# A change to a kernel

A Trainium2 kernel in Tile. Each change is traced through the code before it is run; then its result is given, and at the end why.

## The inputs

From the reference program:

~~~python
D_MODEL = 1024
BATCH = 1
SEQ = 256
DEPTH = 4
GRID_W = 64
CTX_LEN = 256
N_MIXERS = 3
N_HG = (DEPTH + 2) // 3
N_RW = (DEPTH + 1) // 3
N_MLA = DEPTH // 3
NORM_EPS = 1e-6
D_FF = 2816
FFN_CONV_W = 3
HG_HEADS = 8
HG_DK = D_MODEL // HG_HEADS
HG_DV = D_MODEL // HG_HEADS
HG_CHUNK = 64
RW_HEAD = 64
RW_HEADS = D_MODEL // RW_HEAD
RW_DECAY_LORA = 64
RW_AAA_LORA = 64
RW_GATE_LORA = 160
RW_LN_EPS = 64e-5
MLA_HEADS = 16
MLA_NOPE = 64
MLA_ROPE = 32
MLA_V = 64
MLA_Q_LORA = 256
MLA_KV_LORA = 256
MLA_SCALE = (MLA_NOPE + MLA_ROPE) ** -0.5
ROPE_BASE = 10000.0
Q_BLOCK = 128
kernel_name = 'hybrid_hgrn2_rwkv7_mla_prefix_trunk'
_first_inputs = setup_inputs
_narrow_inputs = setup_inputs
~~~

The reference program's inputs, by name, type and shape:

~~~text
x: float32 [1, 256, 1024]
c: float32 [1, 1024]
ctx: float32 [1, 256, 1024]
c_ctx: float32 [1024]
w_mod: float32 [4, 1024, 6144]
b_mod: float32 [4, 6144]
norm1: float32 [4, 1024]
norm2: float32 [4, 1024]
ffn_w_in: float32 [4, 1024, 5632]
ffn_conv: float32 [4, 3, 2816]
ffn_conv_b: float32 [4, 2816]
ffn_w_out: float32 [4, 2816, 1024]
hg_w_in: float32 [2, 1024, 5120]
hg_lb: float32 [2, 2, 1024]
hg_norm: float32 [2, 128]
hg_w_o: float32 [2, 1024, 1024]
rw_mu: float32 [1, 6, 1024]
rw_w_rkv: float32 [1, 3, 1024, 1024]
rw_w0: float32 [1, 2, 1024]
rw_w1: float32 [1, 2, 1024, 64]
rw_w2: float32 [1, 2, 64, 1024]
rw_a0: float32 [1, 2, 1024]
rw_a1: float32 [1, 2, 1024, 64]
rw_a2: float32 [1, 2, 64, 1024]
rw_g1: float32 [1, 1024, 160]
rw_g2: float32 [1, 160, 1024]
rw_k_k: float32 [1, 1024]
rw_k_a: float32 [1, 1024]
rw_r_k: float32 [1, 16, 64]
rw_ln_w: float32 [1, 1024]
rw_ln_b: float32 [1, 1024]
rw_w_o: float32 [1, 1024, 1024]
mla_w_dqkv: float32 [1, 1024, 544]
mla_q_norm: float32 [1, 256]
mla_kv_norm: float32 [1, 256]
mla_w_uq: float32 [1, 256, 1536]
mla_w_ukv: float32 [1, 256, 2048]
mla_w_o: float32 [1, 1024, 1024]
norm_f: float32 [1024]
~~~

## The kernel

This version passes the check below. Parts that the changes do not touch are left out, as marked.

~~~python
import math
from contextlib import ExitStack, nullcontext
import numpy as np
import concourse.bass as bass
import concourse.tile as tile
from concourse import mybir
from concourse.masks import make_identity
F32 = mybir.dt.float32
F32R = mybir.dt.float32r
AF = mybir.ActivationFunctionType
ALU = mybir.AluOpType
PSUM = bass.MemoryType.PSUM
P = 128
D = 1024
KT = D // P
NT = 512
CTX = 256
DEPTH = 4
DFF = 2816
FB = DFF // P
EPS = 1e-6
HG_MM = 3
HG_TR = 1
# ... lines 24 to 36 stand in the diff
RP_L = (1, 3, 5, 7)
RP_T2 = 5
RW_T2 = 6
RW_TAG = {"t": "ax", "s": "ax", "g": "ax", "m": "ax", "r": "ax"}
RW_N = {"ax": 4, "w": 2, "y": 1}
RW_STAGE = 112.9
RW_B = 1
RW_W = 1
RW_BO = 2
RW_VT = 1
# ... lines 47 to 52 stand in the diff
          ("DVE", "PE"): 0.2, ("DVE", "DVE"): 0.127, ("DVE", "Act"): 0.13, ("DVE", "Pool"): 0.1, ("DVE", "SP"): 1.3,
          ("Act", "PE"): 0.26, ("Act", "DVE"): 0.2, ("Act", "Act"): 0.143, ("Act", "Pool"): 0.2, ("Act", "SP"): 1.3,
          ("Pool", "PE"): 0.26, ("Pool", "DVE"): 0.2, ("Pool", "Act"): 0.2, ("Pool", "Pool"): 0, ("Pool", "SP"): 1.3,
          ("SP", "PE"): 0, ("SP", "DVE"): 0, ("SP", "Act"): 0, ("SP", "Pool"): 0, ("SP", "SP"): 0}
RW_COST = {"end": 0.01, "vload": (0.73, 1.2), "vhigh": 0.52, "vlow": 0.6, "vmm": (2.62, 0.0, 6144), "vkeep": 0.48, "vout": (0.73, 1.2),
# ... lines 58 to 60 left out
           "gather": (2.3, 1.0), "ones": 0.04, "iout": (5.3, 1.5), "pair": (1.07, 0.0, 256), "keepw": 0.4, "corner": 0.63, "bturn": 0.34,
# ... lines 62 to 106 left out
SEGS = [(0, 256), (256, 512)]
# ... lines 108 to 116 left out
    def tile(self, ring):
        return {"ring": ring, "left": 0, "end": 0.0}
    def add(self, engine, name, fn, deps=(), takes=(), uses=(), tag=None, cost=None):
# ... lines 120 to 130 left out
        free, live, ready, order = {}, {r: [] for r in self.rings}, [], []
# ... lines 132 to 198 left out
class Trunk:
    def __init__(self, tc, stack, a):
# ... lines 201 to 204 left out
        self.cst = stack.enter_context(tc.tile_pool(name="cst", bufs=1, reuse_waits="tile"))
        self.dr = stack.enter_context(tc.tile_pool(name="dr", bufs=2, space=bass.MemoryType.DRAM, reuse_waits="tile"))
# ... lines 207 to 213 stand in the diff
        self.pax = st.enter_context(self.tc.tile_pool(name="pax", bufs=ax, space=PSUM, reuse_waits="tile"))
    def psmm(self):
        return self.pmm.tile([P, NT], F32, tag="mm", name="mm")
    def psax(self, tag="ax", bufs=None):
        return self.pax.tile([P, NT], F32, tag=tag, name=tag, bufs=bufs)
    def consts(self):
        nc = self.nc
        self.ident = self.cst.tile([P, P], F32, name="ident")
        make_identity(nc, self.ident)
        self.ones = self.cst.tile([P, 2], F32, name="ones")
# ... lines 224 to 233 left out
        self.xT = [self.cst.tile([P, NT], F32, name=f"xT{k}") for k in range(KT)]
# ... lines 235 to 301 left out
        steps = self.mod(l, raw, psum1)
        for _ in range(5):
# ... lines 304 to 308 left out
        self.sc = self.cst.tile([P, KT, 32], F32, name="sc")
# ... lines 310 to 312 left out
    def mod_tiles(self, l):
        m = self.md.tile([P, 48, 2], F32, tag="mod", name="mod")
        g1 = self.md.tile([P, 16, 2], F32, tag="g1", name="g1")
        self.mods[l] = (m, g1)
    def mod_part(self, l, g, pt):
        nc = self.nc
        m, g1 = self.mods[l]
# ... lines 320 to 331 left out
    def mod(self, l, raw, psum=None):
        nc = self.nc
        psum = psum or self.psax
        self.mod_tiles(l)
        for g in range(3):
            ps = psum()
            for k in range(KT):
                if k % 2 == 0:
                    yield
                for i in range(4):
                    t = raw()
                    c0 = (4 * g + i) * NT
# ... lines 344 to 352 left out
    def mod_in_pool(self, l, st, bufs):
        mp = st.enter_context(self.tc.tile_pool(name="mp", bufs=bufs, reuse_waits="tile"))
        return self.mod(l, lambda: mp.tile([P, NT], F32, tag="mraw", name="mraw"))
    def split(self, pool, src, tag, eng_lo=None, n=NT):
        nc = self.nc
        hi = pool.tile([P, NT], F32R, tag=tag, name=tag + "h")
        lo = pool.tile([P, NT], F32R, tag=tag, name=tag + "l")
        nc.scalar.copy(hi, src)
        (eng_lo or nc.vector).tensor_tensor(out=lo, in0=src, in1=hi.bitcast(F32), op=ALU.subtract)
# ... lines 362 to 368 stand in the diff
            f = t.rearrange("p a b -> p (a b)")[:, :nk * nc_]
            return f.rearrange("p (a b) -> p a b", b=nc_)
        r, h, w = v(raw), v(hi), v(lo)
        nc.sync.dma_start(out=r, in_=ap)
        nc.scalar.copy(h, r)
        nc.vector.tensor_tensor(out=w, in0=r, in1=h.bitcast(F32), op=ALU.subtract)
        return h, w
    def presplit(self, st):
        nc, a = self.nc, self.a
        pool = st.enter_context(self.tc.tile_pool(name="pre", bufs=2, reuse_waits="tile"))
        self.pre = {}
        for n, w in (("k", a["rw_w_rkv"][0, 1]), ("r", a["rw_w_rkv"][0, 0]), ("v", a["rw_w_rkv"][0, 2]), ("o", a["rw_w_o"][0])):
            self.pre[n] = self.dr.tile([P, 2, KT, D], F32, tag=f"pre{n}", name=f"pre{n}", bufs=1)
            for k in range(KT):
                for c in (slice(0, NT), slice(NT, D)):
                    raw = pool.tile([P, NT], F32, tag="praw", name="praw", bufs=1)
# ... lines 385 to 392 left out
    def mm3(self, ps, wh, wl, xh, xl, start, stop):
        nc = self.nc
        nc.tensor.matmul(ps, lhsT=wh, rhs=xh, start=start, stop=False)
        nc.tensor.matmul(ps, lhsT=wh, rhs=xl, start=False, stop=False)
        nc.tensor.matmul(ps, lhsT=wl, rhs=xh, start=False, stop=stop)
    def dense2(self, wap, c0, k0, xs, sl):
        v = wap.rearrange("(k p) n -> p k n", p=P)
        nk = len(xs)
        ps = [self.psmm(), self.psmm()]
        for ks in range(0, nk, 4):
            ke = min(ks + 4, nk)
            wh, wl = self.weights(v[:, k0 + ks:k0 + ke, c0:c0 + 256], ke - ks, 256)
            for k in range(ks, ke):
                for b in range(2):
                    self.mm3(ps[b][:, sl], wh[:, k - ks, b * P:(b + 1) * P], wl[:, k - ks, b * P:(b + 1) * P],
                             xs[k][0][:, sl], xs[k][1][:, sl], k == 0, k == nk - 1)
        return ps
    def dense1(self, wap, c0, k0, xs, sl):
        v = wap.rearrange("(k p) n -> p k n", p=P)
        nk = len(xs)
        ps = self.psmm()
        wh, wl = self.weights(v[:, k0:k0 + nk, c0:c0 + P], nk, P)
# ... lines 415 to 417 left out
    def rsqrt(self, src, shape, scale, eps):
        nc = self.nc
        v, r, t = (self.sm.tile(shape, F32, tag=f"rs{i}{shape[1]}", name=f"rs{i}") for i in range(3))
        nc.vector.tensor_scalar(out=v, in0=src, scalar1=scale, scalar2=eps, op0=ALU.mult, op1=ALU.add)
        nc.scalar.activation(r, v, AF.Ln)
        nc.scalar.activation(r, r, AF.Exp, scale=-0.5)
        nc.vector.tensor_tensor(out=t, in0=r, in1=r, op=ALU.mult)
        nc.vector.scalar_tensor_tensor(out=t, in0=t, scalar=-0.5, in1=v, op0=ALU.mult, op1=ALU.mult)
        nc.vector.scalar_tensor_tensor(out=r, in0=t, scalar=1.5, in1=r, op0=ALU.add, op1=ALU.mult)
        return r
    def table(self, name="natural_log_exp_and_others"):
        self.tc.keep_in_program_order(self.nc.scalar.preload_act_table_set(name))
    def rstd(self, src, n, scale, eps, segtiles, ps=("ax", None), t2=("t2", None)):
        nc = self.nc
        st = self.psax(*ps)
        lo, hi = segtiles[0] * P, (segtiles[-1] + 1) * P
        sqs = []
        for k, t in enumerate(src):
            sq = self.t2(*t2)
            nc.scalar.activation(sq[:, lo:hi], t[:, lo:hi], AF.Square)
            if len(src) == 8 and k not in (0, 4, 7):
                acc = sqs[-1]
                (nc.gpsimd if k < 4 else nc.vector).tensor_tensor(out=acc[:, lo:hi], in0=acc[:, lo:hi], in1=sq[:, lo:hi], op=ALU.add)
            else:
                sqs.append(sq)
        for k, sq in enumerate(sqs):
            for j in segtiles:
                nc.tensor.matmul(st[:, j:j + 1], lhsT=sq[:, j * P:(j + 1) * P], rhs=self.ones[:, 0:1],
                                 start=(k == 0 and j == segtiles[0]),
                                 stop=(k == len(sqs) - 1 and j == segtiles[-1]))
        j0, j1 = segtiles[0], segtiles[-1] + 1
        rr = self.rsqrt(st[:, j0:j1], [P, j1 - j0], scale, eps)
        bc = self.psax(*ps)
        for j in segtiles:
            nc.tensor.transpose(bc[:, j * P:(j + 1) * P], rr[:, j - j0:j - j0 + 1].to_broadcast([P, P]), self.ident)
        return bc
    def norm_mod(self, l, w, segs, pool, tag, tiles=None, ps=("ax", None)):
        nc = self.nc
        self.table()
        m, g1 = self.mods[l]
        toks = [j for s in segs for j in (2 * s, 2 * s + 1)]
        bc = self.rstd(self.xT, D, 1.0 / D, EPS, toks, ps)
        out = []
        for k in range(KT):
            xn = self.t2()
            if tiles is not None:
                nc.vector.tensor_tensor(out=xn, in0=self.xT[k], in1=bc, op=ALU.mult)
                for s in segs:
                    sl = slice(*SEGS[s])
                    nc.scalar.activation(tiles[k][:, sl], xn[:, sl], AF.Identity, scale=g1[:, 8 * w + k, s:s + 1], bias=m[:, 24 * w + k, s:s + 1])
                out.append(tiles[k])
                continue
            hi = pool.tile([P, NT], F32R, tag=tag, name=tag + "h")
            lo = pool.tile([P, NT], F32R, tag=tag, name=tag + "l")
            for s in segs:
                sl = slice(*SEGS[s])
                sh = m[:, 24 * w + k, s:s + 1]
                nc.vector.scalar_tensor_tensor(out=xn[:, sl], in0=self.xT[k][:, sl], scalar=g1[:, 8 * w + k, s:s + 1],
                                               in1=bc[:, sl], op0=ALU.mult, op1=ALU.mult)
                nc.scalar.activation(hi[:, sl], xn[:, sl], AF.Identity, bias=sh)
                nc.vector.scalar_tensor_tensor(out=lo[:, sl], in0=xn[:, sl], scalar=sh, in1=hi[:, sl].bitcast(F32),
# ... lines 479 to 484 stand in the diff
        nc = self.nc
        m, _ = self.mods[l]
        for s in segs:
            sl = slice(*SEGS[s])
            nc.vector.scalar_tensor_tensor(out=self.xT[n][:, sl], in0=ps[:, sl], scalar=m[:, which * 8 + n, s:s + 1],
                                           in1=self.xT[n][:, sl], op0=ALU.mult, op1=ALU.add)
# ... lines 491 to 512 left out
    def sigm(self, src, sl, t2=("t2", None)):
# ... lines 514 to 518 left out
    def silu(self, src, sl, t2=("t2", None)):
        nc = self.nc
        l = self.sigm(src, sl, t2)
        nc.scalar.activation(l[:, sl], l[:, sl], AF.Exp, scale=-1.0)
        nc.vector.tensor_tensor(out=l[:, sl], in0=l[:, sl], in1=src[:, sl], op=ALU.mult)
        return l
    def hgrn(self, l, j, segs, start=None):
        nc, a = self.nc, self.a
        sl = slice(SEGS[segs[0]][0], SEGS[segs[-1]][1])
        allt = slice(0, NT)
# ... lines 529 to 535 stand in the diff
            self.tp = st.enter_context(self.tc.tile_pool(name="ht", bufs=HG_T2, reuse_waits="tile"))
            sp = st.enter_context(self.tc.tile_pool(name="hs", bufs=16, reuse_waits="tile"))
            it = [hp.tile([P, D], F32, name=f"it{q}") for q in range(4)]
            nxt = iter(()) if start is None else self.start(
# ... lines 540 to 548 stand in the diff
                    for k in range(2):
                        for q in range(4):
                            ts = slice(q * P, (q + 1) * P)
                            hh, hl = h[k0 + k]
                            first, last = k0 + k == 0, k0 + k == KT - 1
                            nc.tensor.matmul(ps[q], lhsT=hh[:, ts], rhs=wh[:, k], start=first, stop=False)
                            nc.tensor.matmul(ps[q], lhsT=hh[:, ts], rhs=wl[:, k], start=False, stop=False)
                            nc.tensor.matmul(ps[q], lhsT=hl[:, ts], rhs=wh[:, k], start=False, stop=last)
                for q in range(4):
                    nc.scalar.copy(it[q][:, n0:n0 + NT], ps[q])
# ... lines 559 to 569 left out
            def gates(hd):
                q = self.silu(self.dense1(W, hd * P, 0, h, sl), sl)
                kf, lf = [], []
                for d in range(2):
# ... lines 574 to 578 left out
                    if j > 0:
# ... lines 580 to 582 left out
                        nc.scalar.activation(L, L, AF.Ln, scale=om, bias=lb)
# ... lines 584 to 586 left out
            os_ = []
            pre = gates(0)
            for hd in range(8):
                cur = pre
                if hd < 7:
                    pre = gates(hd + 1)
# ... lines 593 to 605 stand in the diff
        nc.scalar.activation(t[:, sl], o[:, sl], AF.Identity, scale=self.col("hg_norm", j))
        nc.vector.tensor_tensor(out=t[:, sl], in0=t[:, sl], in1=g[:, sl], op=ALU.mult)
        bc = self.rstd([o], P, 1.0 / P, EPS, list(range(sl.start // P, 4)), ("rd", HG_RD), ("rd", 4))
        nc.vector.tensor_tensor(out=t[:, sl], in0=t[:, sl], in1=bc[:, sl], op=ALU.mult)
        hi = pool.tile([P, NT], F32R, tag="oh", name="oh", bufs=16)
        lo = pool.tile([P, NT], F32R, tag="oh", name="ol", bufs=16)
        nc.scalar.copy(hi[:, sl], t[:, sl])
        nc.vector.tensor_tensor(out=lo[:, sl], in0=t[:, sl], in1=hi[:, sl].bitcast(F32), op=ALU.subtract)
        return hi, lo
    def hg_prep(self, j, q, kk, lf, sp, c_lo):
# ... lines 616 to 618 left out
        for d in range(2):
# ... lines 620 to 622 left out
            src = lf[d]
# ... lines 624 to 654 left out
    def hg_scan(self, hd, pre, it, att_m, am_bd, sp, c_lo):
        nc = self.nc
        qe, pe, kT, kq = pre
        nb = 4 - c_lo // 2
# ... lines 659 to 691 left out
        S = [{}, {}]
        orders = [list(range(8)), [3, 2, 1, 0, 7, 6, 5, 4]]
        for d in range(2):
            cur = None
            od = orders[d]
            for i, c in enumerate(od[:-1]):
# ... lines 698 to 702 left out
                new = sp.tile([P, P], F32, tag="S", name="S")
# ... lines 704 to 708 left out
                S[d][od[i + 1]] = new
        o = self.psax("at", HG_AT)
        ops = []
        for blk in range(c_lo // 2, 4):
            ops.append((2 * blk, it[blk][:, hs], am[:, blk, :]))
        for d in range(2):
            for c in range(c_lo, 8):
                if c in S[d]:
                    ops.append((c, S[d][c], qe[d][:, c * 64:c * 64 + 64]))
# ... lines 718 to 723 stand in the diff
        with ExitStack() as st:
            rk = st.enter_context(tc.tile_pool(name="rk", bufs=1, side="right", reuse_waits="tile"))
            r, k, v, x = (self.dr.tile([KT, P, NT], F32, tag=f"rw{n}", name=f"rw{n}", bufs=1) for n in "rkvx")
            xg = [[rk.tile([P, NT], F32R, name=f"xg{d}{i}") for i in range(2)] for d in range(2)]
            so = [rk.tile([P if i < 2 else 96, NT], F32R, name=f"so{i}") for i in range(3)]
            wg = self.dr.tile([P, 8, D], F32, tag="wg", name="wg", bufs=1)
            wo = self.dr.tile([P, 3, D], F32, tag="wo", name="wo", bufs=1)
# ... lines 731 to 748 left out
            with tc.tile_pool(name="zp", bufs=1, reuse_waits="tile") as zp:
# ... lines 750 to 755 left out
            sv = st.enter_context(ExitStack())
            pv = sv.enter_context(tc.tile_pool(name="pv", bufs=16, reuse_waits="tile"))
            with ExitStack() as s1:
                xv = self.rw_project(l, s1, pv, r, k, xg, so, wg, wo, rn, sel, hone)
            with ExitStack() as s2:
                self.rw_scan(l, s2, sv, zd, rows_of, xv, r, k, v, x, xg, so, wg, wo, rn, sel, half, kc, hone)
    def rw_project(self, l, st, pv, r, k, xg, so, wg, wo, rn, sel, hone):
        nc, a, tc = self.nc, self.a, self.tc
        self.open_w(st)
# ... lines 765 to 771 stand in the diff
            h3, d3 = (t.rearrange("p (s t) -> p s t", t=256) for t in (h[i], d))
            if i in RP_D:
# ... lines 774 to 777 left out
                continue
# ... lines 779 to 783 left out
        sl = slice(0, NT)
        def mix(j):
            xs = []
# ... lines 787 to 792 left out
        def two(n, k0, n0):
            _, hi, lo = (t.rearrange("p (a b) -> p a b", b=NT) if t is not None else t for t in self.wtiles(False))
# ... lines 795 to 797 left out
        def dense4(name, xs, done, nxt):
            for n0 in range(0, D, NT):
# ... lines 800 to 802 left out
                for k0 in range(0, KT, 2):
                    wh, wl = two(name, k0, n0)
# ... lines 805 to 812 left out
        def lora(ap, m, xs):
            raw, hi, lo = self.wtiles()
# ... lines 815 to 852 left out
        xs = mix(1)
        ps = lora(both(a["rw_w1"][0]), P, xs)
# ... lines 855 to 867 left out
        xs = dense4("k", mix(2), done_k, 4)
# ... lines 869 to 877 left out
        ps = self.psax()
# ... lines 879 to 882 left out
        ps = lora(both(a["rw_a1"][0]), P, xs)
# ... lines 884 to 886 left out
        xs = mix(5)
# ... lines 888 to 903 left out
        g1 = a["rw_g1"][0].rearrange("(k p) n -> p k n", p=P)
        ps = lora([(0, P, g1[:, :, :P])], P, xs)
        t = self.t2("kp", 6)
        nc.scalar.activation(t, ps, AF.Tanh, scale=0.5)
# ... lines 908 to 910 left out
        ps = lora([(32 * i, 32, g1[:, :, P:]) for i in range(3)], 96, xs)
# ... lines 912 to 917 left out
    def rw_scan(self, l, st, sv, zd, rows_of, xv, dr_, dk, dv, dx, xg, so, wg, wo, rn, sel, half, kc, hone):
# ... lines 919 to 923 left out
        tp = st.enter_context(tc.tile_pool(name="st", bufs=RW_T2, side="right", reuse_waits="tile"))
        bp = st.enter_context(tc.tile_pool(name="sb", bufs=4, side="right", reuse_waits="tile"))
        sp = st.enter_context(tc.tile_pool(name="ss", bufs=4, side="right", reuse_waits="tile"))
        c1 = st.enter_context(tc.tile_pool(name="sc", bufs=1, side="right", reuse_waits="tile"))
        vp = sv.enter_context(tc.tile_pool(name="vp", bufs=2, reuse_waits="tile"))
        late = {}
        def lp():
            if not late:
                sv.close()
                late["p"] = st.enter_context(tc.tile_pool(name="sl", bufs=2, reuse_waits="tile"))
# ... lines 934 to 958 left out
            x = tp.tile([P, NT], F32, tag="t2", name="t2")[:, :P]
# ... lines 960 to 969 left out
        def t2():
            return tp.tile([P, NT], F32, tag="t2", name="t2")
# ... lines 972 to 982 left out
        J = [{} for _ in range(8)]
# ... lines 984 to 990 left out
        def scaled(n, res):
# ... lines 992 to 1010 left out
                    nc.tensor.matmul(g["bc"][:, halves[s]], lhsT=sel[:, 2 * (p0 + s):2 * (p0 + s) + 2].rearrange("p a b -> p (a b)"), rhs=rn[:, ts], start=True, stop=True)
# ... lines 1012 to 1041 left out
            def x(d, i):
                if not i:
                    res[d]["X"] = bp.tile([P, 8, 2, 64], F32, tag="X", name="X")
                X = res[d]["X"]
# ... lines 1046 to 1063 left out
                t = g["ks"] = res[0]["bo"] = lp().tile([P, NT], F32, tag="bo", name="bo", bufs=RW_BO)
# ... lines 1065 to 1086 left out
            t, kk = tile_of(S), tile_of("t2")
# ... lines 1088 to 1092 left out
                    t, e[d, i] = tile_of(S), tile_of("t2")
# ... lines 1094 to 1105 left out
                kas[d] = tile_of("t2")
# ... lines 1107 to 1119 left out
            kh = tile_of("t2")
            j["khigh"] = job("Act", "high", khigh, [j["rk"]], [kh], [ks])
            kl = tile_of("t2")
# ... lines 1123 to 1125 left out
        def products(n, res):
            g, j = {}, J[n]
            def product(d, c0):
# ... lines 1129 to 1132 left out
                X, B = res[d]["X"], Bs[d][n % RW_B]
# ... lines 1134 to 1192 left out
                    res[d]["S"] = lp().tile([P, 8, 2, 64], F32, tag="S", name="S", bufs=2)
# ... lines 1194 to 1197 left out
                    nc.gpsimd.tensor_copy(res[d]["S"][HR[h], 0:8:4, h], late["fin"][HR[h], d, p0:p0 + 2])
# ... lines 1199 to 1210 left out
            def step(t):
                x, m = res[0]["inv"], 15 - t
                w = sp.tile([P, 64], F32, tag="itmp", name="itmp", bufs=2)[:, :t * m].rearrange("p (s c) -> p s c", c=m)
                nc.vector.tensor_tensor(out=w, in0=x[:, :t, t:t + 1].to_broadcast([P, t, m]), in1=x[:, t:t + 1, t + 1:].to_broadcast([P, t, m]), op=ALU.mult)
                nc.vector.tensor_tensor(out=x[:, :t, t + 1:], in0=x[:, :t, t + 1:], in1=w, op=ALU.add)
# ... lines 1216 to 1327 left out
                sc = g["sc", d] = lp().tile([P, 2, 64], F32, tag=f"sc{d}", name="sc", bufs=1)
# ... lines 1329 to 1374 left out
                            nc.vector.scalar_tensor_tensor(out=o, in0=src, scalar=pc[q, i:i + 1], in1=g["sc", d][q, s], op0=ALU.mult, op1=ALU.add)
# ... lines 1376 to 1436 left out
                nc.gpsimd.tensor_tensor(out=g["sl"], in0=g["sq"], in1=g["sh"].bitcast(F32), op=ALU.subtract)
# ... lines 1438 to 1467 left out
                g["hi"] = lp().tile([P, NT], F32R, tag="oh", name="oh", bufs=1)
                nc.scalar.copy(g["hi"], g["t"])
            def low():
                g["lo"] = lp().tile([P, NT], F32R, tag="ol", name="ol", bufs=1)
                nc.gpsimd.tensor_tensor(out=g["lo"], in0=g["t"], in1=g["hi"].bitcast(F32), op=ALU.subtract)
# ... lines 1473 to 1484 left out
                    late["acc"] = lp().tile([P, 4, NT], F32, tag="acc", name="acc", bufs=1)
# ... lines 1486 to 1542 left out
                t = tile_of("t2")
# ... lines 1544 to 1578 left out
        def modulation(layers):
# ... lines 1580 to 1583 left out
                t = g["raw", u] = sp.tile([P, 4, 256], F32, tag="mraw", name="mraw", bufs=1)
# ... lines 1585 to 1591 left out
                    nc.tensor.matmul(g["ps"][32 * c:32 * c + 32, halves[f]], lhsT=self.sc[:, k, :], rhs=g["raw", u][:, c], start=k == 0 and f == 0,
                                     stop=k == KT - 1 and f == 1, tile_position=(0, 32 * c))
            def keep():
# ... lines 1595 to 1606 left out
                t = tile_of("mraw")
# ... lines 1608 to 1631 left out
    def perm_split(self, hi, lo, raw, base, dst, nk):
        nc = self.nc
        def v(t, c, b):
            return t[:, :, c:c + 32].rearrange("p k (a b i) -> p k a b i", a=2, b=2)[:, :, :, b, :]
        for b in range(2):
# ... lines 1637 to 1643 stand in the diff
        sl = slice(0, NT)
# ... lines 1645 to 1651 stand in the diff
            sp = st.enter_context(self.tc.tile_pool(name="ms", bufs=8, reuse_waits="tile"))
            rope = hp.tile([P, NT], F32, name="rope")
# ... lines 1654 to 1663 stand in the diff
                    t = self.t2()
                    nc.scalar.activation(t, ps[b], AF.Identity, scale=self.col(nm, b))
                    nc.vector.tensor_tensor(out=t, in0=t, in1=bc, op=ALU.mult)
                    xs.append(self.split(ap2(hp, 8), t, "lat"))
                lat.append(xs)
            cq, ckv = lat
            raw, hi, lo = self.wtiles()
            r3 = raw[:, :KT * 96].rearrange("p (k c) -> p k c", c=96)
# ... lines 1672 to 1689 left out
            def group(h0):
                raw, qh, ql = self.wtiles()
# ... lines 1692 to 1697 left out
                wh, wl = self.weights(ukv[:, :, h0 * P:h0 * P + 512], 2, 512)
                for q in range(4):
                    ps = self.psax("pt", ML_PT)
                    ts = slice(q * P, (q + 1) * P)
                    for k in range(2):
# ... lines 1703 to 1705 left out
                        nc.tensor.matmul(o3, lhsT=xh[:, ts], rhs=v[0], start=k == 0, stop=False)
                        nc.tensor.matmul(o3, lhsT=xh[:, ts], rhs=v[1], start=False, stop=False)
                        nc.tensor.matmul(o3, lhsT=xl[:, ts], rhs=v[0], start=False, stop=k == 1)
                    (nc.vector.tensor_copy if q % 2 else nc.scalar.copy)(vt[q][:, h0 * 64:h0 * 64 + 256], ps[:, :256])
                return h4, l4, wh, wl
            def probs(hd, w):
                h4, l4, wh, wl = w
                i = hd % 4
# ... lines 1714 to 1720 stand in the diff
                    self.mm3(ps, wh[:, k, i * P:(i + 1) * P], wl[:, k, i * P:(i + 1) * P], ckv[k][0], ckv[k][1], k == 0, k == 1)
                key = kt[hd % 4]
                nc.scalar.copy(key[:64], ps[:64])
                pb = []
                for q in range(4):
                    n = CTX if q < 2 else NT
                    sc = self.psax("sc", ML_SC)
                    nc.tensor.matmul(sc[:, :n], lhsT=q_s[:, q * P:(q + 1) * P], rhs=key[:, :n], start=True, stop=True)
# ... lines 1729 to 1735 stand in the diff
                    nc.vector.tensor_scalar(out=p[:, :n], in0=p[:, :n], scalar1=sm, scalar2=None, op0=ALU.mult)
                    pb.append(p)
                return pb
            def turned(pb):
                pt = []
                for kk in range(3):
                    ps = self.psax("pt", ML_PT)
# ... lines 1743 to 1749 left out
            def attended(hd, pts):
# ... lines 1751 to 1759 left out
                return self.split(ap2(hp, 16), t, "h")
            os_, pbs, pts = [], [], []
            for hd in range(16 + ML_LAG):
# ... lines 1763 to 1766 left out
                d = hd - ML_LAG
                if d >= 0:
# ... lines 1769 to 1776 stand in the diff
        n = ns * 256
        conv = self.off["ffn_conv"] + l * 3 * FB
        cb = self.off["ffn_conv_b"] + l * FB
        def seg3(t):
            return t[:, sl].rearrange("p (s t) -> p s t", t=256)
# ... lines 1782 to 1792 stand in the diff
            for j0, j1 in ((0, 12), (12, 22)):
                us = []
# ... lines 1795 to 1801 stand in the diff
                        c = self.t2()
                        nc.scalar.activation(c[:, sl], pa[b][:, sl], AF.Identity, bias=self.prm[:, cb + j + b:cb + j + b + 1], scale=w[1])
                        c3, p3 = seg3(c), seg3(pa[b])
# ... lines 1805 to 1807 left out
                        nc.scalar.activation(s[:, sl], c[:, sl], AF.Silu)
                        ss.append(s)
# ... lines 1810 to 1823 stand in the diff
    def final(self):
        nc = self.nc
        out = self.a["out"]
# ... lines 1827 to 1834 stand in the diff
                nc.vector.scalar_tensor_tensor(out=xn[:, CTX:], in0=self.xT[k][:, CTX:], scalar=self.col("norm_f", k), in1=bc[:, CTX:],
                                               op0=ALU.mult, op1=ALU.mult)
                for j in range(2):
                    ps = self.psax()
                    nc.tensor.transpose(ps[:, :P], xn[:, CTX + j * P:CTX + (j + 1) * P], self.ident)
# ... lines 1840 to 1842 left out
class ap2:
    def __init__(self, pool, bufs):
        self.pool, self.bufs = pool, bufs
    def tile(self, shape, dt, tag, name):
        return self.pool.tile(shape, dt, tag=tag, name=name, bufs=self.bufs)
# ... lines 1848 to 1862 left out
    return {"rope": t, "sel": sel}
def trunk(tc, **a):
# ... lines 1865 to 1879 stand in the diff
_INS = ["x", "c", "ctx", "c_ctx", "w_mod", "b_mod", "norm1", "norm2", "ffn_w_in", "ffn_conv", "ffn_conv_b", "ffn_w_out", "hg_w_in",
        "hg_lb", "hg_norm", "hg_w_o", "rw_mu", "rw_w_rkv", "rw_w0", "rw_w1", "rw_w2", "rw_a0", "rw_a1", "rw_a2", "rw_g1", "rw_g2",
        "rw_k_k", "rw_k_a", "rw_r_k", "rw_ln_w", "rw_ln_b", "rw_w_o", "mla_w_dqkv", "mla_q_norm", "mla_kv_norm", "mla_w_uq",
        "mla_w_ukv", "mla_w_o", "norm_f"]
# ... lines 1884 to 1891 left out
    for name, table in extra().items():
# ... lines 1893 to 1900 left out
~~~

## The check

Each version is built for the chip and then run in the instruction-level simulator with its race detector on. The run must end, and the outputs must be finite and agree with the reference within bounds. A version can fail by a data race, a semaphore race, a deadlock, NaN or inf, wrong values, a read of memory that it has not written, or a refusal by the build. The simulator fills memory that was never written with NaN and refuses most reads of bytes that still belong to an earlier tile. Tile gives a tile its slot at its first write; tiles of one tag take their slots in the order in which the code first writes them, while other ready work may be reordered; a deadlock over slots is found when the kernel is built.

## Change 1, to the kernel above

~~~diff
--- before.py
+++ after.py
@@ -24,13 +24,12 @@
 HG_AT = 1
 HG_S = 2
 HG_RD = 1
-HG_T2 = 14
+HG_T2 = 12
 HG_A = 6
 ML_MM = 4
 ML_SC = 2
 ML_PT = 1
 ML_O = 1
-ML_P = 10
 ML_LAG = 1
 RP_X = 32
 RP_D = (2, 4, 6)
@@ -47,6 +46,7 @@
 RW_RO = 3
 RW_G2 = 1
 RW_OW = 2
+FF_U = 32
 RW_VW = 2
 RW_M = 40
 RW_LAT = {("PE", "PE"): 0, ("PE", "DVE"): 0.2, ("PE", "Act"): 0.2, ("PE", "Pool"): 0.2, ("PE", "SP"): 1.3,
@@ -207,7 +207,8 @@
         self.md = stack.enter_context(tc.tile_pool(name="md", bufs=4, reuse_waits="tile"))
         self.sm = stack.enter_context(tc.tile_pool(name="sm", bufs=2, reuse_waits="tile"))
         self.mods = {}
-    def open_w(self, st):
+    def open_w(self, st, raw=4):
+        self.wraw = raw
         self.wp = st.enter_context(self.tc.tile_pool(name="wp", bufs=3, reuse_waits="tile"))
     def open_ps(self, st, mm=4, ax=4):
         self.pmm = st.enter_context(self.tc.tile_pool(name="pmm", bufs=mm, space=PSUM, reuse_waits="tile"))
@@ -362,7 +363,7 @@
         return hi, lo
     def weights(self, ap, nk, nc_):
         nc = self.nc
-        raw = self.wp.tile([P, 4, 256], F32, tag="wraw", name="wraw", bufs=4)
+        raw = self.wp.tile([P, 4, 256], F32, tag="wraw", name="wraw", bufs=self.wraw)
         hi = self.wp.tile([P, 4, 256], F32R, tag="whi", name="whi")
         lo = self.wp.tile([P, 4, 256], F32R, tag="wlo", name="wlo")
         def v(t):
@@ -479,6 +480,112 @@
                                                op0=ALU.add, op1=ALU.subtract)
             out.append((hi, lo))
         return out
+    def open_n(self, st):
+        self.nq = st.enter_context(self.tc.tile_pool(name="nq", bufs=1, reuse_waits="tile"))
+        self.tail = None
+    def settle(self, l, which, n, src, segs, last):
+        nc = self.nc
+        m, _ = self.mods[l]
+        sl = slice(SEGS[segs[0]][0], SEGS[segs[-1]][1])
+        x = self.xT[n]
+        for s in segs:
+            q = slice(*SEGS[s])
+            nc.vector.scalar_tensor_tensor(out=x[:, q], in0=src(s), scalar=m[:, which * 8 + n, s:s + 1], in1=x[:, q], op0=ALU.mult, op1=ALU.add)
+        if n == 0 and "acc" not in self.sq:
+            self.sq["acc"] = self.nq.tile([P, NT], F32, tag="acc", name="acc", bufs=1)
+        if n == 0:
+            nc.scalar.activation(self.sq["acc"][:, sl], x[:, sl], AF.Square)
+            return
+        if last:
+            if n not in self.sq:
+                self.sq[n] = self.nq.tile([P, NT], F32, tag="sq", name="sq", bufs=2)
+            nc.scalar.activation(self.sq[n][:, sl], x[:, sl], AF.Square)
+            return
+        if len(segs) == 1:
+            t = self.nq.tile([P, 256], F32, tag="xn", name="xn", bufs=2)
+        else:
+            t = self.nq.tile([P, NT], F32, tag="sq", name="sq", bufs=2)
+        nc.scalar.activation(t, x[:, sl], AF.Square)
+        a = self.sq["acc"]
+        nc.vector.tensor_tensor(out=a[:, sl], in0=a[:, sl], in1=t, op=ALU.add)
+    def norm_stat(self, segs, psum):
+        nc = self.nc
+        toks = [j for s in segs for j in (2 * s, 2 * s + 1)]
+        st = psum()
+        for i, (k, sq) in enumerate(self.sq.items()):
+            for j in toks:
+                nc.tensor.matmul(st[:, j:j + 1], lhsT=sq[:, j * P:(j + 1) * P], rhs=self.ones[:, 0:1], start=(i == 0 and j == toks[0]),
+                                 stop=(i == len(self.sq) - 1 and j == toks[-1]))
+        return self.rsqrt(st[:, toks[0]:toks[-1] + 1], [P, len(toks)], 1.0 / D, EPS)
+    def norm_spread(self, rr, segs, psum):
+        bc = psum()
+        j0 = 2 * segs[0]
+        for j in range(j0, 2 * segs[-1] + 2):
+            self.nc.tensor.transpose(bc[:, j * P:(j + 1) * P], rr[:, j - j0:j - j0 + 1].to_broadcast([P, P]), self.ident)
+        return bc
+    def norm_tail(self, l, w, h, s, psum):
+        nc = self.nc
+        m, g1 = self.mods[l]
+        rr = self.norm_stat([s], psum[0])
+        yield
+        bc = self.norm_spread(rr, [s], psum[-1])
+        sl = slice(*SEGS[s])
+        for k in range(KT):
+            hi, lo = h[k]
+            xn = self.nq.tile([P, 256], F32, tag="xn", name="xn", bufs=2)
+            sh = m[:, 24 * w + k, s:s + 1]
+            nc.vector.scalar_tensor_tensor(out=xn, in0=self.xT[k][:, sl], scalar=g1[:, 8 * w + k, s:s + 1], in1=bc[:, sl], op0=ALU.mult, op1=ALU.mult)
+            nc.scalar.activation(hi[:, sl], xn, AF.Identity, bias=sh)
+            nc.vector.scalar_tensor_tensor(out=lo[:, sl], in0=xn, scalar=sh, in1=hi[:, sl].bitcast(F32), op0=ALU.add, op1=ALU.subtract)
+    def norm_tiles(self):
+        return [tuple(self.nq.tile([P, NT], F32R, tag="h", name="h" + n, bufs=16) for n in "hl") for _ in range(KT)]
+    def leave(self, l, which, segs, nxt, blocks, psum):
+        nl, nw = nxt
+        self.table()
+        h = self.norm_tiles() if nw is not None else None
+        first = iter(())
+        for s in segs:
+            for done in blocks(s):
+                for n, src in done:
+                    self.settle(l, which, n, lambda _: src, [s], n >= KT - 2)
+                next(first, None)
+            for _ in first:
+                pass
+            if s != segs[-1]:
+                first = self.norm_tail(nl, nw, h, s, psum) if nw is not None else iter([self.rr.append(self.norm_stat([s], psum[0]))])
+        if nw is None:
+            self.rr.append(self.norm_stat([segs[-1]], psum[0]))
+        self.next = h
+        self.tail = (lambda psum: self.norm_tail(nl, nw, h, segs[-1], psum)) if nw is not None else None
+    def dense2s(self, wap, c0, k0, xs, segs, step, ps=None):
+        v = wap.rearrange("(k p) n -> p k n", p=P)
+        nk = len(xs)
+        g = []
+        for ks in range(0, nk, 4):
+            ke = min(ks + 4, nk)
+            g.append((ks, ke, *self.weights(v[:, k0 + ks:k0 + ke, c0:c0 + 256], ke - ks, 256)))
+        for s in segs:
+            sl = slice(*SEGS[s])
+            p = [self.psmm(), self.psmm()] if ps is None else ps
+            for ks, ke, wh, wl in g:
+                for k in range(ks, ke):
+                    for b in range(2):
+                        self.mm3(p[b][:, sl], wh[:, k - ks, b * P:(b + 1) * P], wl[:, k - ks, b * P:(b + 1) * P],
+                                 xs[k][0][:, sl], xs[k][1][:, sl], k == 0, k == nk - 1)
+                if ke < nk:
+                    yield None
+            yield p
+    def arrive(self, wap, c0, segs, psum):
+        tail = self.tail(psum)
+        ps = [self.psmm(), self.psmm()]
+        if len(segs) == 1:
+            for _ in tail:
+                pass
+        for _ in self.dense2s(wap, c0, 0, self.next, segs, None, ps):
+            next(tail, None)
+        for _ in tail:
+            pass
+        return ps
     def t2(self, tag="t2", bufs=None):
         return self.tp.tile([P, NT], F32, tag=tag, name=tag, bufs=bufs)
     def residual(self, l, which, n, ps, segs):
@@ -529,7 +636,7 @@
         c_lo = sl.start // 64
         W = a["hg_w_in"][j]
         with ExitStack() as st:
-            self.open_w(st)
+            self.open_w(st, 3)
             self.open_ps(st, HG_MM, 1)
             hp = st.enter_context(self.tc.tile_pool(name="ha", bufs=1, reuse_waits="tile"))
             self.reset = self.resets(hp, (0, 1))
@@ -540,9 +647,30 @@
                 start, lambda: hp.tile([P, NT], F32R, tag="oh", name="mraw", bufs=16).bitcast(F32), it,
                 lambda: self.psax("at", HG_AT), lambda: self.psax("S", HG_S))
             next(nxt, None)
-            h = self.norm_mod(l, 0, [0, 1], ap2(hp, 16), "h", ps=("rd", HG_RD))
             v = W.rearrange("(k p) n -> p k n", p=P)
-            for n0 in range(0, D, NT):
+            wide = [(0, NT), (NT, NT)]
+            if self.tail is None:
+                h = self.norm_mod(l, 0, [0, 1], ap2(self.nq, 16), "h", ps=("rd", HG_RD))
+            else:
+                h, tail = self.next, self.tail([lambda: self.psax("rd", HG_RD), lambda: self.psax("at", HG_AT)])
+                wide = [(NT, NT)]
+                for n0 in (0, 256):
+                    ps = [self.psmm() for _ in range(HG_MM)] + [self.psax("S", HG_S) for _ in range(4 - HG_MM)]
+                    g = [self.weights(v[:, k0:k0 + 4, D + n0:D + n0 + 256], 4, 256) for k0 in (0, 4)]
+                    for s in range(2):
+                        for i, (wh, wl) in enumerate(g):
+                            for k in range(4):
+                                for q in (2 * s, 2 * s + 1):
+                                    ts = slice(q * P, (q + 1) * P)
+                                    hh, hl = h[4 * i + k]
+                                    first, last = 4 * i + k == 0, 4 * i + k == KT - 1
+                                    nc.tensor.matmul(ps[q][:, :256], lhsT=hh[:, ts], rhs=wh[:, k], start=first, stop=False)
+                                    nc.tensor.matmul(ps[q][:, :256], lhsT=hh[:, ts], rhs=wl[:, k], start=False, stop=False)
+                                    nc.tensor.matmul(ps[q][:, :256], lhsT=hl[:, ts], rhs=wh[:, k], start=False, stop=last)
+                            next(tail, None)
+                        for q in (2 * s, 2 * s + 1):
+                            nc.scalar.copy(it[q][:, n0:n0 + 256], ps[q][:, :256])
+            for n0, _ in wide:
                 ps = [self.psmm() for _ in range(HG_MM)] + [self.psax("S", HG_S) for _ in range(4 - HG_MM)]
                 for k0 in range(0, KT, 2):
                     wh, wl = self.weights(v[:, k0:k0 + 2, D + n0:D + n0 + NT], 2, NT)
@@ -593,13 +721,49 @@
                 g = self.silu(self.dense1(W, 2 * D + hd * P, 0, h, sl), sl, ("g", 2))
                 o = self.hg_scan(hd, cur, it, att_m, am_bd, sp, c_lo)
                 os_.append(self.hg_read(j, o, g, sl, hp))
-            for h0, h1 in ((0, HG_A), (HG_A, 8)):
-                self.out_proj(l, a["hg_w_o"][j], h0, os_[h0:h1], sl, segs)
+            self.out_proj(l, a["hg_w_o"][j], 0, os_[:HG_A], sl, segs)
+            self.last_few(l, 2, a["hg_w_o"][j], HG_A, os_[HG_A:], segs, (l, 1), [lambda: self.psax("rd", HG_RD), lambda: self.psax("at", HG_AT)],
+                          lambda u: self.psmm() if u < 3 else self.psax("S", HG_S))
     def out_proj(self, l, wap, k0, xs, sl, segs):
         for nb in range(0, KT, 2):
             ps = self.dense2(wap, nb * P, k0, xs, sl)
             for b in range(2):
                 self.residual(l, 2, nb + b, ps[b], segs)
+    def last_pairs(self, l, which, wap, k0, xs, sl, segs, nxt, psum, step=None):
+        self.sq = {}
+        self.rr = []
+        for nb in range(0, KT - 2, 2):
+            if step:
+                step()
+            ps = self.dense2(wap, nb * P, k0, xs, sl)
+            for b in range(2):
+                self.settle(l, which, nb + b, lambda s, b=b: ps[b][:, slice(*SEGS[s])], segs, False)
+        steps = self.dense2s(wap, (KT - 2) * P, k0, xs, segs, None)
+        def blocks(s):
+            for p in steps:
+                if p is None:
+                    yield ()
+                    continue
+                yield [(KT - 2 + b, p[b][:, slice(*SEGS[s])]) for b in range(2)]
+                return
+        self.leave(l, which, segs, nxt, blocks, psum)
+    def last_few(self, l, which, wap, k0, xs, segs, nxt, psum, banks):
+        self.sq = {}
+        self.rr = []
+        v = wap.rearrange("(k p) n -> p k n", p=P)
+        nk = len(xs)
+        g = [self.weights(v[:, k0:k0 + nk, c0:c0 + NT], nk, NT) for c0 in (0, NT)]
+        def blocks(s):
+            sl = slice(*SEGS[s])
+            for u in range(4):
+                ps = banks(u)
+                wh, wl = g[u // 2]
+                for b in range(2):
+                    c = slice((2 * (u % 2) + b) * P, (2 * (u % 2) + b + 1) * P)
+                    for k in range(nk):
+                        self.mm3(ps[:, 256 * b:256 * b + 256], wh[:, k, c], wl[:, k, c], xs[k][0][:, sl], xs[k][1][:, sl], k == 0, k == nk - 1)
+                yield [(2 * u + b, ps[:, 256 * b:256 * b + 256]) for b in range(2)]
+        self.leave(l, which, segs, nxt, blocks, psum)
     def hg_read(self, j, o, g, sl, pool):
         nc = self.nc
         t = self.t2("rd", 4)
@@ -718,6 +882,17 @@
         for i, (c, lt, rh) in enumerate(ops):
             nc.tensor.matmul(o[:, c * 64:c * 64 + rh.shape[1]], lhsT=lt, rhs=rh, start=(i == 0), stop=(i == len(ops) - 1))
         return o
+    def norm_whole(self, l, tiles):
+        nc = self.nc
+        m, g1 = self.mods[l]
+        for s in range(2):
+            sl = slice(*SEGS[s])
+            bc = self.norm_spread(self.rr[s], [s], self.psax)
+            for k in range(KT):
+                xn = self.t2()
+                nc.vector.tensor_tensor(out=xn[:, sl], in0=self.xT[k][:, sl], in1=bc[:, sl], op=ALU.mult)
+                nc.scalar.activation(tiles[k][:, sl], xn[:, sl], AF.Identity, scale=g1[:, k, s:s + 1], bias=m[:, k, s:s + 1])
+        return tiles
     def rwkv(self, l, segs):
         nc, a, tc = self.nc, self.a, self.tc
         sl = slice(0, NT)
@@ -765,7 +940,7 @@
         self.open_ps(st)
         self.tp = st.enter_context(tc.tile_pool(name="pt", bufs=RP_T2, reuse_waits="tile"))
         pp = st.enter_context(tc.tile_pool(name="pa", bufs=1, reuse_waits="tile"))
-        h = self.norm_mod(l, 0, [0, 1], None, None, tiles=[pp.tile([P, NT], F32, name=f"ph{i}") for i in range(KT)])
+        h = self.norm_whole(l, [pp.tile([P, NT], F32, name=f"ph{i}") for i in range(KT)])
         dx = []
         for i in range(KT):
             d = pp.tile([P, NT], F32, name=f"dx{i}")
@@ -1637,7 +1812,7 @@
             nc.scalar.copy(v(hi, dst, b), v(raw, base, 1 - b))
             nc.vector.tensor_tensor(out=v(lo, dst, b), in0=v(raw, base, 1 - b), in1=v(hi.bitcast(F32), dst, b), op=ALU.subtract)
     def wtiles(self, raw=True):
-        return (self.wp.tile([P, 1024], F32, tag="wraw", name="wraw", bufs=4) if raw else None, self.wp.tile([P, 1024], F32R, tag="whi", name="whi"),
+        return (self.wp.tile([P, 1024], F32, tag="wraw", name="wraw", bufs=self.wraw) if raw else None, self.wp.tile([P, 1024], F32R, tag="whi", name="whi"),
                 self.wp.tile([P, 1024], F32R, tag="wlo", name="wlo"))
     def mla(self, l, segs):
         nc, a = self.nc, self.a
@@ -1645,7 +1820,7 @@
         W = a["mla_w_dqkv"][0]
         scale = (64 + 32) ** -0.5
         with ExitStack() as st:
-            self.open_w(st)
+            self.open_w(st, 3)
             self.open_ps(st, ML_MM, 1)
             hp = st.enter_context(self.tc.tile_pool(name="ma", bufs=1, reuse_waits="tile"))
             self.tp = st.enter_context(self.tc.tile_pool(name="mt", bufs=4, reuse_waits="tile"))
@@ -1654,10 +1829,14 @@
             nc.scalar.dma_start(out=rope, in_=a["rope"])
             sel = hp.tile([P, P], F32, name="sel")
             nc.scalar.dma_start(out=sel, in_=a["sel"])
-            h = self.norm_mod(l, 0, [0, 1], ap2(hp, 16), "h", ps=("sc", ML_SC))
+            sc = [lambda: self.psax("sc", ML_SC)]
             lat = []
             for w, nm in ((0, "mla_q_norm"), (1, "mla_kv_norm")):
-                ps = self.dense2(W, 256 * w, 0, h, sl)
+                if w:
+                    ps = self.dense2(W, 256 * w, 0, h, sl)
+                else:
+                    ps = self.arrive(W, 0, segs, sc)
+                    h = self.next
                 bc = self.rstd(ps, 256, 1.0 / 256, EPS, [0, 1, 2, 3], ("sc", ML_SC))
                 xs = []
                 for b in range(2):
@@ -1714,7 +1893,7 @@
                 ps = self.psmm()
                 for k in range(2):
                     self.mm3(ps, h4[:, k * 4 + i], l4[:, k * 4 + i], cq[k][0], cq[k][1], k == 0, k == 1)
-                q_s = self.t2("q", 2)
+                q_s = self.nq.tile([P, NT], F32R, tag="h", name="q", bufs=16).bitcast(F32)
                 nc.vector.tensor_tensor(out=q_s, in0=ps, in1=rope, op=ALU.mult)
                 ps = self.psmm()
                 for k in range(2):
@@ -1729,7 +1908,7 @@
                     mx = sp.tile([P, 1], F32, tag="mx", name="mx")
                     nc.vector.reduce_max(mx, sc[:, :n], axis=mybir.AxisListType.X)
                     nc.vector.tensor_scalar(out=mx, in0=mx, scalar1=-scale, scalar2=None, op0=ALU.mult)
-                    p = self.t2("p", ML_P)
+                    p = self.nq.tile([P, NT], F32R, tag="h", name="p", bufs=16).bitcast(F32)
                     sm = sp.tile([P, 1], F32, tag="sm", name="sm")
                     nc.scalar.activation(p[:, :n], sc[:, :n], AF.Exp, bias=mx, scale=scale, accum_out=sm)
                     nc.vector.reciprocal(sm, sm)
@@ -1769,8 +1948,8 @@
                     pts.append(turned(pbs[d]))
                     if d % 2:
                         os_.append(attended(d - 1, pts[d - 1:]))
-            self.out_proj(l, a["mla_w_o"][0], 0, os_, sl, segs)
-    def ffn(self, l, segs, mod=None, pre=False):
+            self.last_pairs(l, 2, a["mla_w_o"][0], 0, os_, sl, segs, (l, 1), sc)
+    def ffn(self, l, segs, mod=None, pre=False, nxt_norm=None):
         nc, a = self.nc, self.a
         sl = slice(SEGS[segs[0]][0], SEGS[segs[-1]][1])
         ns = len(segs)
@@ -1782,11 +1961,15 @@
         with ExitStack() as st:
             self.open_w(st)
             self.open_ps(st)
-            nxt = iter(()) if mod is None else self.mod_in_pool(mod, st, 8)
+            nxt = iter(()) if mod is None else self.mod_in_pool(mod, st, 4 if pre else 8)
             spl = self.presplit(st) if pre else iter(())
             ap = st.enter_context(self.tc.tile_pool(name="fa", bufs=1, reuse_waits="tile"))
             self.tp = st.enter_context(self.tc.tile_pool(name="ft", bufs=8, reuse_waits="tile"))
-            h = self.norm_mod(l, 1, segs, ap2(ap, 16), "h")
+            ax = [self.psax]
+            if self.tail is None:
+                h = self.norm_mod(l, 1, segs, ap2(self.nq, 16), "h")
+            else:
+                h = self.next
             def steps(n):
                 for _ in range(n):
                     next(spl, None)
@@ -1795,7 +1978,10 @@
                 for j in range(j0, j1, 2):
                     next(nxt, None)
                     steps(4)
-                    pa = self.dense2(a["ffn_w_in"][l], j * P, 0, h, sl)
+                    if j or self.tail is None:
+                        pa = self.dense2(a["ffn_w_in"][l], j * P, 0, h, sl)
+                    else:
+                        pa = self.arrive(a["ffn_w_in"][l], 0, segs, ax)
                     ss = []
                     for b in range(2):
                         w = [self.prm[:, conv + i * FB + j + b:conv + i * FB + j + b + 1] for i in range(3)]
@@ -1810,14 +1996,22 @@
                     pv = self.dense2(a["ffn_w_in"][l], DFF + j * P, 0, h, sl)
                     for b in range(2):
                         nc.vector.tensor_tensor(out=ss[b][:, sl], in0=ss[b][:, sl], in1=pv[b][:, sl], op=ALU.mult)
-                        hi = ap.tile([P, NT], F32R, tag="u", name="uh", bufs=34)
-                        lo = ap.tile([P, NT], F32R, tag="u", name="ul", bufs=34)
+                        hi = ap.tile([P, NT], F32R, tag="u", name="uh", bufs=FF_U)
+                        lo = ap.tile([P, NT], F32R, tag="u", name="ul", bufs=FF_U)
                         nc.scalar.copy(hi[:, sl], ss[b][:, sl])
                         nc.vector.tensor_tensor(out=lo[:, sl], in0=ss[b][:, sl], in1=hi[:, sl].bitcast(F32), op=ALU.subtract)
                         us.append((hi, lo))
-                for nb in range(0, KT, 2):
+                def step():
                     next(nxt, None)
                     steps(3)
+                if j0:
+                    self.last_pairs(l, 5, a["ffn_w_out"][l], j0, us, sl, segs, nxt_norm, ax, step)
+                    for g in (nxt, spl):
+                        for _ in g:
+                            pass
+                    continue
+                for nb in range(0, KT, 2):
+                    step()
                     ps = self.dense2(a["ffn_w_out"][l], nb * P, j0, us, sl)
                     for b in range(2):
                         self.residual(l, 5, nb + b, ps[b], segs)
@@ -1827,8 +2021,7 @@
         with ExitStack() as st:
             self.tp = st.enter_context(self.tc.tile_pool(name="et", bufs=8, reuse_waits="tile"))
             op = st.enter_context(self.tc.tile_pool(name="eo", bufs=1, reuse_waits="tile"))
-            self.table()
-            bc = self.rstd(self.xT, D, 1.0 / D, EPS, [2, 3])
+            bc = self.norm_spread(self.rr[0], [1], self.psax)
             ot = [op.tile([P, D], F32, name=f"ot{j}") for j in range(2)]
             for k in range(KT):
                 xn = self.t2()
@@ -1865,15 +2058,21 @@
     with ExitStack() as stack:
         t = Trunk(tc, stack, a)
         t.consts()
+        keep = ExitStack()
+        t.open_n(keep)
         for l in range(DEPTH):
             segs = [0, 1] if l < DEPTH - 1 else [1]
+            before = l + 1 < DEPTH and (l + 1) % 3 == 1
             if l % 3 == 0:
                 t.hgrn(l, l // 3, segs, None if l in t.mods else l)
             elif l % 3 == 1:
+                keep.close()
                 t.rwkv(l, segs)
+                t.open_n(keep)
             else:
                 t.mla(l, segs)
-            t.ffn(l, segs, l + 1 if l + 1 < DEPTH and l + 1 not in t.mods else None, (l + 1) % 3 == 1 and l + 1 < DEPTH)
+            t.ffn(l, segs, l + 1 if l + 1 < DEPTH and l + 1 not in t.mods else None, before, (l + 1, None if before or l + 1 == DEPTH else 0))
+        keep.close()
         with ExitStack() as st:
             t.open_ps(st)
             t.final()
~~~

### Trace

1. Hunks in order.
- Constants: HG_T2 14→12, ML_P removed, FF_U=32.
- `open_w`, `weights`, `wtiles`: "wraw" depth is 3 in hgrn and mla, 4 elsewhere.
- New pool `nq`: "h" 16×2 KiB, "acc" 1×2, "sq" 2×2, "xn" 2×1, 40 KiB per partition. New helpers `settle`, `norm_stat`, `norm_spread`, `norm_tail`, `leave`, `dense2s`, `arrive`.
- hgrn: `h` lives in `nq`; a tail path with 256-wide groups; `last_few` on "mm", "S", "rd", "at".
- `last_pairs`, `last_few` added; rwkv uses `norm_whole` with `self.rr`.
- mla: `arrive`, `q_s` and `p` in tag "h" of `nq`, `last_pairs` on "sc".
- ffn: "mraw" 4 when `pre`, `arrive`, "u" 32, `last_pairs`.
- final reads `self.rr[0]` and drops `table()`; trunk opens `nq` and closes it around rwkv.

2. Does each phase find the state it expects? l=0: tail None, `norm_mod`; `last_few` sets a tail for (0,1) and ffn 0 arrives. ffn 0 has `before` true, so nw=None and `rr` gets segment 0, then segment 1. `norm_whole` reads `rr[0]`, `rr[1]`. `open_n` resets tail, so ffn 1 uses `norm_mod` and leaves (2,0). mla arrives and leaves (2,1); ffn 2 leaves (3,0) with segs [0,1], so hgrn 3 has both segments of `h`. hgrn 3 leaves segment 1 only. ffn 3 appends one `rr`, which `norm_spread(self.rr[0], [1], ...)` spreads to columns 256:512, the `CTX:` range final reads. The chain matches.

3. Does `rr` survive? It comes from `sm`, opened on the outer stack, tag "rs12", bufs 2. ffn 0 holds exactly two, and `norm_whole` is the first norm in `rw_project`. Closing `nq` does not touch them.

4. Is every square written before `norm_stat` reads it? `last_pairs`, segs [0,1]: n=0 writes `acc[:, 0:512]`; n=1..5 take a "sq" slot each, released by the add. For s=0, n=6,7 create `sq[6]`, `sq[7]` and write 0:256; `norm_stat([0])` reads tokens j=0,1, columns 0:256. For s=1 the same tiles get 256:512 before the tail reads j=2,3. `last_few` calls `settle` with `[s]`: n=0 writes `acc[:, sl]`, n=1..5 use the [P,256] "xn", n=6,7 are `last`. All eight feature blocks enter once. The `src` lambdas are called inside `settle` at once, so no late binding arises.

5. Written-bits. The Trainium skill, "PSUM — Partial Sum Buffer", states that a starting matmul clears the bits of the whole bank but not the data, and warns against two open groups both starting. `norm_stat` starts only at `i == 0 and j == toks[0]`; the second column finds clear bits and overwrites, then i=1,2 add. In `arrive`, `ps[b][:, 0:256]` finishes k=0..7 before segment 1 starts in the same bank, so finished data stays. In `last_few`, b=0 runs k=0,1 to its stop before b=1 starts. The hgrn tail path uses one bank per q. Matmuls complete in program order, so no group is cut.

6. Is segment 1 of `h` written before it is read? `arrive`, nk=8: `yield None` after ks=0 advances the tail through `norm_stat`; `yield p` advances it through `norm_spread` and all eight hi/lo writes; only then is segment 1 traced. With one segment, `for _ in tail` drains first. hgrn: s=0 calls `next(tail)` at i=0 and i=1, then s=1 reads tokens 2,3. `it[q]` gets 0:256, 256:512, then 512:1024 from `wide`. Segment 0 was written in `leave` by `first`, drained by `for _ in first`.

7. Are the modulation tiles ready? `norm_tail` for layer l+1 is now traced inside ffn l. `mod` shows 3×4=12 yields, so 13 calls finish it. ffn makes 6+4+5+3=18 calls before `leave`. In hgrn 0 no drain follows the old `out_proj` calls, so the generator ended earlier already; its stepping lines are left out.

8. Slots of "h" (16). In ffn the old 16 are last read by the `pv` dense2 at j=20, traced before `last_pairs`; the new 16 take slots at first write, afterwards. hgrn likewise ends its reads at hd=7. In mla each head takes one q and four p; with ML_LAG=1 two heads give 10 live, under 16. The reads of `h` for the rope key sit in left-out lines placed before `group` and `probs`. The last p is consumed by `turned` before `norm_tail` writes. No printed cycle forms.

9. Weight and other slots. `dense2s` holds all groups across both segments: ffn nk=10 gives groups 0:4, 4:8, 8:10, three against "whi"/"wlo" bufs 3, an exact fit, and earlier groups are released by earlier matmuls. mla, `arrive`, `last_few` and the hgrn tail hold two. Each raw is freed by its split, so depth 3 suffices for `weights`. "u": 24 tiles in the first half; the ninth tile of the second half needs a slot freed by the first down-projection, traced earlier. "xn" tiles are each consumed by the next two or three instructions. The peak use of "t2" in `gates` and `hg_prep` is left out, so 12 cannot be counted.

10. PSUM counts. hgrn keeps 3+1+1+2+1=8 banks, no new tag; `norm_tail` uses "rd" for `st` and "at" for `bc`, both released after head 7. mla takes `st` and `bc` from "sc", depth 2. `last_pairs` takes two "mm" per segment from 4. In ffn, `arrive` takes two "ax" beside the `mod` accumulator, within 4.

11. Operands. `settle` has one PSUM tensor input on VectorE, with SBUF `in1` and scalar; `norm_tail` and `norm_whole` have `bc` as the only PSUM input. No GpSimd operand is added. `q_s` and `p` are 4-byte views of 4-byte tiles, written and read as F32, alignment unchanged; on a builder check for that view the Trainium skill does not say. Tile generates the waits, so the removed `rstd` and `table()` in final carry no manual semaphore, and final no longer runs Ln or Exp.

12. SBUF growth per partition. hgrn: +8 (`nq` extras) −4 (wraw) −4 (t2) = 0. ffn: +8 −4 = +4 KiB, and −4 with `pre`. rwkv: `nq` is closed. mla: +40 −24 (q, p) −4 = +12 KiB, because `attended` still keeps "h" in `hp`. Several mla tiles are left out, so the total cannot be formed.

13. Weighing. No printed line gives a fault that is certain. Possible faults, in the order they would be met: no space in mla (+12 KiB), then a slot deadlock from HG_T2=12; both rest on unseen lines. The riskiest new access is the segment-1 read of `h` in `arrive` and the hgrn tail path, closed by `next(tail, None)` running the writes before those matmuls are traced. The version should pass.

Verdict before the run: it passes the check (chance of passing: 76 in 100).

### Result

The version passed the check.

## Why change 1 passed

A near version deadlocked:

~~~text
DeadlockException: Deadlock detected!
Tile sq_4035 (needed by I-4036, InstActivation from kernel.py::505) is waiting for a slot of tag 'sq' (without tag= or offset=, a tile's tag is its name) of pool 'nq' (bufs=2); all of that tag's slots are held by sq_4014, sq_4017.
Tile mraw_4468 (needed by I-4469, InstDMACopy from kernel.py::345) is waiting for a slot of tag 'mraw' (without tag= or offset=, a tile's tag is its name) of pool 'mp' (bufs=4); all of that tag's slots are held by mraw_4456, mraw_4459, mraw_4462, mraw_4465.
[cut]
~~~

From that version to this one:

~~~diff
--- before.py
+++ after.py
@@ -502,8 +502,11 @@
             nc.scalar.activation(self.sq[n][:, sl], x[:, sl], AF.Square)
             return
-        t = self.nq.tile([P, NT], F32, tag="sq", name="sq", bufs=2)
-        nc.scalar.activation(t[:, sl], x[:, sl], AF.Square)
+        if len(segs) == 1:
+            t = self.nq.tile([P, 256], F32, tag="xn", name="xn", bufs=2)
+        else:
+            t = self.nq.tile([P, NT], F32, tag="sq", name="sq", bufs=2)
+        nc.scalar.activation(t, x[:, sl], AF.Square)
         a = self.sq["acc"]
-        nc.vector.tensor_tensor(out=a[:, sl], in0=a[:, sl], in1=t[:, sl], op=ALU.add)
+        nc.vector.tensor_tensor(out=a[:, sl], in0=a[:, sl], in1=t, op=ALU.add)
     def norm_stat(self, segs, psum):
         nc = self.nc
~~~

The tightest place is tag "sq" of `nq`, `bufs=2`. `self.sq[6]` and `self.sq[7]` take both slots at segment 0 and keep them until the `norm_stat` of the last segment reads them. `last_few` goes through `leave` segment by segment, so blocks n=1..5 of segment 1 are settled while both slots are held.

The near version gave those temporary squares tag "sq" too. The cycle follows from the code: the square for n=1 needs a third slot, a slot frees only after segment 1's `norm_stat`, and that reads `acc`, which needs the add of that square. The message shows it: sq_4035 waits for a slot held by sq_4014 and sq_4017, likely `self.sq[6]` and `self.sq[7]` in the first `hgrn`. The wait of mraw_4468 is likely only queued behind it; `bufs=4` for "mraw" also stands in the passing version. The build finds such a deadlock, so no program results.

`if len(segs) == 1:` closes it by taking `tag="xn"`, whose tiles are freed by the following add. The `else` branch keeps "sq" safely: only `last_pairs` reaches it, and it settles n=1..5 before `leave` creates `self.sq[6]`. The rule, from the code and the message: a tag's tiles that dependencies keep live at the same time must not exceed its `bufs`. The chip was not run.

The trace in hindsight. Step 4 touched the deciding line ("n=1..5 use the [P,256] "xn""), but only as a write-before-read check. Steps 8 and 9 never counted the two "sq" slots held across segments, and step 13 named another access as riskiest.

Step 9 is false in "consumed by the next two or three instructions": one instruction in `settle`, two in `norm_tail`.

Steps 7, 8, 9 ("t2"), 10 and 12 rested partly on left-out lines. The pass settles the open doubts for the build and simulator: mla's +12 KiB fits, `HG_T2 = 12` does not deadlock, and the F32 view of "h" tiles is accepted.

To carry over. When a change keeps tiles of a tag alive across an outer loop, as `self.sq[6]` and `self.sq[7]` across segments, count that tag's live tiles against `bufs` on the second trip, for every caller, including temporaries that the held tiles' last reader depends on.
